# A change to a kernel

A Trainium2 kernel in raw Bass. Each change is traced through the code before it is run; then its result is given, and at the end why.

## The inputs

From the reference program:

~~~python
D_MODEL = 1024
BATCH = 1
SEQ = 256
DEPTH = 1
DEC_BATCH = 8
DEC_SEQ = 4
PAST_LEN = 2048
PAGE_SIZE = 128
D_MIX = D_MODEL
GLA_WIDTH = D_MIX // 2
GLA_HEADS = 4
GLA_DV = GLA_WIDTH // GLA_HEADS
GLA_KDIM = GLA_WIDTH // 2
GLA_DK = GLA_KDIM // GLA_HEADS
GLA_LOWRANK = 16
GLA_NORMALIZER = 16.0
HGRN_WIDTH = D_MIX - GLA_WIDTH
HGRN_EXPAND = 128
HGRN_HEADS = HGRN_WIDTH // HGRN_EXPAND
HGRN_DK = HGRN_EXPAND
HGRN_FDIM = HGRN_HEADS * HGRN_DK
HGRN_DV = HGRN_WIDTH // HGRN_HEADS
D_IN = 2 * GLA_KDIM + 2 * GLA_WIDTH + GLA_LOWRANK + 2 * HGRN_FDIM + 2 * HGRN_WIDTH
CHUNK = 64
N_EXPERTS = 32
TOP_K = 4
D_FF = D_MODEL
SWIGLU_LIMIT = 7.0
SWIGLU_ALPHA = 1.702
MOE_BLOCK = 128
PLE_DIM = 256
EPS = 1e-6
kernel_name = 'hymba_gla_hgrn2_moe_ple_step'
_drawn_inputs = setup_inputs
def setup_inputs(seed: int = 0) -> dict:
    key = jax.random.key(seed)
    ks = jax.random.split(key, 25)
    f32 = jnp.float32
    def nrm(k, shape, scale):
        return jax.random.normal(k, shape, f32) * scale
    return {
        'x_prompt': nrm(ks[0], (BATCH, SEQ, D_MODEL), 1.0),
        'x_sample': nrm(ks[1], (DEC_BATCH, DEC_SEQ, D_MODEL), 1.0),
        'p_prompt': nrm(ks[2], (DEPTH, BATCH, SEQ, PLE_DIM), 1.0),
        'p_sample': nrm(ks[3], (DEPTH, DEC_BATCH, DEC_SEQ, PLE_DIM), 1.0),
        'state_gla': nrm(ks[4], (DEPTH, DEC_BATCH, GLA_HEADS, GLA_DK, GLA_DV), 0.5),
        'state_hgrn': nrm(ks[5], (DEPTH, DEC_BATCH, HGRN_HEADS, HGRN_DK, HGRN_DV), 0.5),
        'g_mix': 1.0 + nrm(ks[6], (DEPTH, D_MODEL), 0.1),
        'w_in': nrm(ks[7], (DEPTH, D_MODEL, D_IN), D_MODEL ** -0.5),
        'w_gk2': nrm(ks[8], (DEPTH, GLA_LOWRANK, GLA_KDIM), GLA_LOWRANK ** -0.5),
        'b_gk2': nrm(ks[9], (DEPTH, GLA_KDIM), 0.1),
        'gn_gla': 1.0 + nrm(ks[10], (DEPTH, GLA_DV), 0.1),
        'lb_logits': nrm(ks[11], (DEPTH + 1, HGRN_FDIM), 0.1),
        'gn_hgrn': 1.0 + nrm(ks[12], (DEPTH, HGRN_DV), 0.1),
        'w_out': nrm(ks[13], (DEPTH, D_MIX, D_MODEL), D_MIX ** -0.5),
        'g_ffn': 1.0 + nrm(ks[14], (DEPTH, D_MODEL), 0.1),
        'w_router': nrm(ks[15], (DEPTH, D_MODEL, N_EXPERTS), D_MODEL ** -0.5),
        'b_router': nrm(ks[16], (DEPTH, N_EXPERTS), 0.01),
        'w_gu': nrm(ks[17], (DEPTH, N_EXPERTS, D_MODEL, 2 * D_FF), D_MODEL ** -0.5),
        'b_gu': nrm(ks[18], (DEPTH, N_EXPERTS, 2 * D_FF), 0.02),
        'w_dn': nrm(ks[19], (DEPTH, N_EXPERTS, D_FF, D_MODEL), D_FF ** -0.5),
        'b_dn': nrm(ks[20], (DEPTH, N_EXPERTS, D_MODEL), 0.02),
        'g_ple': 1.0 + nrm(ks[21], (DEPTH, D_MODEL), 0.1),
        'w_ple_gate': nrm(ks[22], (DEPTH, D_MODEL, D_MODEL), D_MODEL ** -0.5),
        'w_ple_proj': nrm(ks[23], (DEPTH, PLE_DIM, D_MODEL), PLE_DIM ** -0.5),
        'g_final': 1.0 + nrm(ks[24], (D_MODEL,), 0.1),
    }
def setup_inputs(seed=0):
    import zlib
    import numpy as np
    out = dict(_drawn_inputs(seed))
    spreads = {}
    factors = {'b_gu': 6.013, 'b_dn': 6.925, 'g_ple': 3.56}
    for name, (base, spread) in spreads.items():
        noise = np.random.default_rng([zlib.crc32(name.encode()), seed]).standard_normal(out[name].shape)
        drawn = base * np.exp(spread * noise) if base else spread * noise
        out[name] = __import__('jax').numpy.asarray(drawn.astype(out[name].dtype))
    for name, factor in factors.items():
        out[name] = (out[name] * factor).astype(out[name].dtype)
    return out
~~~

## The kernel

This version passes the check below. Parts that the changes do not touch are left out, as marked.

~~~python
from contextlib import ExitStack
import concourse.bass as bass
from concourse import mybir
F32 = mybir.dt.float32
I32 = mybir.dt.int32
U32 = mybir.dt.uint32
ALU = mybir.AluOpType
ACT = mybir.ActivationFunctionType
AX_X = mybir.AxisListType.X
P = 128
BANK = 512
EPS = 1e-6
SLOTS = 64
SWIGLU_LIMIT = 7.0
# ... lines 15 to 20 left out
    def add(self, ins):
        self.n += 1
        ins.then_inc(self.sem, 1)
    def wait(self):
        self.eng.wait_ge(self.sem, self.base + self.n)
def build(nc, io, out):
    D = io["x_prompt"].shape[2]
    L = io["x_prompt"].shape[1]
    SB, SL = io["x_sample"].shape[:2]
    S = SB * SL
    T = L + S
    E = io["w_router"].shape[2]
    FF = io["w_dn"].shape[2]
# ... lines 34 to 38 left out
    KF = FF // P
    TT = L // P
    NT = TT + 1
# ... lines 42 to 47 left out
    assert GV == HV == HK == P and GK * 2 == P and L == TT * P and S == 32 and BANK >= T
# ... lines 49 to 64 left out
    GU_UNITS, DN_UNITS = KD // 2, 2
    UNITS = GU_UNITS + DN_UNITS
    ROWS_GU, ROWS_DN = D // P // GU_UNITS, FF // P // DN_UNITS
    UCOLS = ROWS_GU * 2 * FF
    UHALF = UCOLS // 2
    assert UCOLS == ROWS_DN * D and ROWS_GU == 2 and ROWS_DN == 4 and UHALF == 2 * FF
    with ExitStack() as ctx:
# ... lines 72 to 119 left out
        gbuf, ubuf, sbuf, hidT, xrow, yrow = (blk[:, i * bc:(i + 1) * bc] for i in range(6))
        y2 = [blk[:, (4 + 2 * i) * bc:(6 + 2 * i) * bc] for i in range(2)]
        assert 8 * bc <= WSLOTS * KD * P and KF == KD and bc == BANK == D // 2 == FF // 2
        tok = sb("tok", [P, NT, D])
# ... lines 124 to 127 left out
        QUAD = 4
        assert E % QUAD == 0 and KD * QUAD * SLOTS <= min(KD * T, 2 * SB * P)
        xsT = [v[:, 0:KD * QUAD * SLOTS].rearrange("p (c x s) -> p c x s", c=KD, x=QUAD)
# ... lines 131 to 148 left out
        squares = tok[:].rearrange("p t d -> p (t d)")[:, 0:KD * T].rearrange("p (c t) -> p c t", t=T)
# ... lines 150 to 153 left out
        v_smp = tok[:, TT, 0:2 * P].rearrange("p (i v) -> p i v", i=2)
# ... lines 155 to 181 left out
        assert FF == D and P == 4 * E and D == 4 * E * 8 and NT * P >= T
        bgu = sb("bgu", [P, 2 * BANK])
# ... lines 184 to 196 left out
        selg = sb("selg", [P, NT, QUAD, SLOTS])
        assert QUAD * SLOTS == 2 * TOPK * E
# ... lines 199 to 201 left out
        memb = sb("memb", [P, NT, E])
        rankp = sb("rankp", [P, NT, E])
        cnt_f = sb("cnt_f", [1, E + 1])
        cnt_i = sb("cnt_i", [1, E + 1], I32)
        sel = sb("sel", [P, NT, QUAD, SLOTS])
        selT = lnbuf
        ps = ctx.enter_context(nc.psum_tensor("ps", [P, 8, BANK], F32))
# ... lines 209 to 289 left out
        xn_done = sem("xn_done")
        xn_copied = sem("xn_copied")
# ... lines 292 to 296 left out
        rank_done = sem("rank_done")
        cnt_ready = sem("cnt_ready")
        u_loaded = [sem(f"u_loaded{i}") for i in range(UNITS + 2)]
        u_used = sem("u_used")
        sel_ready = sem("sel_ready")
        selg_ready = sem("selg_ready")
        bias_ready = sem("bias_ready")
        tok_zeroed = sem("tok_zeroed")
        rows_zeroed = sem("rows_zeroed")
        xg_done = sem("xg_done")
        xs_copied = sem("xs_copied")
        gate_ready = sem("gate_ready")
        up_ready = sem("up_ready")
# ... lines 310 to 336 left out
        ov_cb_done = sem("ov_cb_done")
        ov_added = sem("ov_added")
        pg_done = sem("pg_done")
        pg_sig = sem("pg_sig")
        out_copied = [sem(f"out_copied{t}") for t in range(NT)]
        out_stored = sem("out_stored")
        block = ctx.enter_context(nc.Block())
        LOOP_G = 5
        LATE = LOOP_G * G
        Z_BANK = (0, 0, 0, 4, 0)
        SQ0 = 2
        SQ_LAST = SQ0 + KD + KD // 2
        SUM_BANK = (7, 0, 7)
        P_BANK = (0, 1, 5, 0, 1, 0, 1, 0)
# ... lines 351 to 368 stand in the diff
        U_ALL = E * UNITS
        def unit_src(e, c):
            if c < GU_UNITS:
                n = ROWS_GU * P
                return io["w_gu"][0, e, c * n:(c + 1) * n, :].rearrange("(p k) n -> p (k n)", k=ROWS_GU)
            c, n = c - GU_UNITS, ROWS_DN * P
            return io["w_dn"][0, e, c * n:(c + 1) * n, :].rearrange("(p k) n -> p (k n)", k=ROWS_DN)
        V_SLOT, H_ONCE, S_ONCE = range(UNITS, UNITS + 3)
        places = [ring[:, c * UCOLS:(c + 1) * UCOLS] for c in range(UNITS)] + [late_pair[:], blk[:, 0:UCOLS]]
        slots = [(v[:, 0:UHALF], v[:, UHALF:UCOLS]) for v in places]
        slots.append((s0[:].rearrange("p i b v -> p (i b v)"), acc[:].rearrange("p c t -> p (c t)")[:, 0:UHALF]))
        place_loaded = u_loaded[0:UNITS + 1] + [w_loaded[0], state_loaded[0]]
        earlier_loads = {V_SLOT: 1, H_ONCE: NG + 1, S_ONCE: 1}
        FIRST = (3, 4, 5, H_ONCE, 0, 1, 2, V_SLOT, S_ONCE)
        LOADS = (3, 4, 5, 0, 1, 2, H_ONCE, V_SLOT, S_ONCE)
        assert FIRST.index(H_ONCE) < GU_UNITS and FIRST.index(S_ONCE) <= 2 * GU_UNITS
# ... lines 385 to 395 left out
        slot_of, before, turn = [], [], []
# ... lines 397 to 415 left out
        def most_rows(eng):
            eng.wait_ge(cnt_ready, 1)
            return eng.value_load(cnt_i[0:1, E:E + 1], min_val=0, max_val=T)
        def overflow_blocks(eng, most, body, after=None):
# ... lines 420 to 441 left out
        def _(sp):
# ... lines 443 to 456 left out
            sp.dma_start(tok[:, 0, :], io["x_prompt"][0, 0:P, :]).then_inc(x0_loaded, 16)
# ... lines 458 to 492 left out
            for i in LOADS:
# ... lines 494 to 506 left out
                load_first(FIRST.index(i))
# ... lines 508 to 538 left out
            def store_half(t, half):
                sp.wait_ge(out_copied[t], half + 1)
                sp.dma_start(out[0][0, t * P:(t + 1) * P, half * BANK:(half + 1) * BANK], tok[:, t, half * BANK:(half + 1) * BANK]) \
# ... lines 542 to 546 left out
            sp.dma_start(out[1].rearrange("b l d -> (b l) d"), tok[0:S, TT, :]).then_inc(out_stored, 16)
            sp.wait_ge(out_stored, 16 * 5)
        @block.gpsimd
        def _(pool):
# ... lines 551 to 566 left out
            for q in range(P // E):
                half = q // 2
                pool.dma_start(bgu[q * E:(q + 1) * E, :].rearrange("e (b f) -> e b f", b=2),
                               io["b_gu"][0].rearrange("e (b f) -> e b f", b=2)[:, :, half * BANK:(half + 1) * BANK]) \
# ... lines 571 to 599 left out
            pool.memset(rankp[:], 0.0).then_inc(rows_zeroed, 1)
# ... lines 601 to 609 left out
            pool.memset(tok[32:64, TT, :], 0.0).then_inc(tok_zeroed, 1)
            pool.wait_ge(tok_zeroed, 1)
            pool.memset(tok[64:P, TT, :], 0.0).then_inc(tok_zeroed, 1)
        @block.scalar
        def _(act):
            lk = Links(act, act_link)
            act.dma_start(tok[:, 1, :], io["x_prompt"][0, P:2 * P, :]).then_inc(x_loaded, 16)
            act.dma_start(tok[0:S, TT, :], io["x_sample"].rearrange("b l d -> (b l) d")).then_inc(x_loaded, 16)
            load_vec_rows(act, VEC_PARTS[4:])
            for c in range(KD):
                act.wait_ge(xg0_ready, c + 1)
                act.copy(hT[:, c, :], ps[:, c, 0:T]).then_inc(xT_copied, 1)
# ... lines 622 to 648 left out
            act.copy(r1T[:], ps[:, 7, 0:T]).then_inc(r1_copied, 1)
# ... lines 650 to 653 left out
            def copy_groups(g0, g1):
                for g in range(g0, g1):
                    for j in range(G):
                        act.wait_ge(z_done, g * G + j + 1)
                        act.copy(z[:, g * G + j, :], ps[:, Z_BANK[g] + j, 0:T]).then_inc(z_copied, 1)
# ... lines 659 to 676 left out
            def copy_late(i, bank):
                act.wait_ge(z_done, LATE + i + 1)
                act.copy(z[:, LATE + i, :], ps[:, bank, 0:T]).then_inc(z_copied, 1)
# ... lines 680 to 691 left out
            def copy_heads(*heads):
                for h in heads:
                    act.wait_ge(o_done, h + 1)
                    act.copy(o_raw[:, h, :], ps[:, O_BANK[h], 0:T]).then_inc(o_copied, 1)
# ... lines 696 to 707 left out
                act.activation(squares[:, c, :], hT[:, c, :], ACT.Square).then_inc(sq_ready, 1)
            inv_rms(1)
            act.wait_ge(rc_done, 1)
            act.copy(rcol[:, 0:TT], ps[:, 0, 0:TT * P:P]).then_inc(rc_copied, 1)
            act.copy(rcol[0:S, TT:NT], ps[0:S, 0, TT * P:TT * P + 1]).then_inc(rc_copied, 1)
            act.wait_ge(rc_copied, 2)
            for t, (t0, n) in enumerate(tiles):
                act.wait_ge(xn_done, t + 1)
                act.activation(tok[0:n, t, :].rearrange("n (j k p) -> n j k p", k=ROWS_GU, p=P),
                               ps[0:n, XN_BANK[t]:XN_BANK[t] + 2, :].rearrange("p b n -> p (b n)")
                               .rearrange("n (j p k) -> n j k p", k=ROWS_GU, p=P), ACT.Copy,
                               scale=rcol[0:n, t:t + 1]).then_inc(xn_copied, 1)
                if t == 0:
                    act.wait_ge(pk_ready, 1)
# ... lines 722 to 733 stand in the diff
                act.wait_ge(u_used, used(e, UNITS - 1))
                to = y2[e // 2 % 2][(e % 2) * SLOTS:(e % 2 + 1) * SLOTS]
                if e < E - 1:
                    for half in range(2):
                        act.copy(to[:, half * BANK:(half + 1) * BANK], ps[half * SLOTS:(half + 1) * SLOTS, 5, :]).then_inc(yr_copied, 1)
# ... lines 739 to 758 stand in the diff
                act.wait_ge(hT_done, e + 1)
                act.copy(hidT if e < E - 1 else hid_last, ps[:, 3, :]).then_inc(hT_copied, 1)
                if e == E - 1:
# ... lines 762 to 769 stand in the diff
                    copy_gathered(1, 1)
                    copy_gathered(1, 2)
                if e >= QUAD and e + QUAD < E:
                    copy_gathered(e // QUAD + 1, e % QUAD)
                if e % 2 == 1:
                    act.wait_ge(st_done, e // 2 + 1)
                    act.copy(selT[:], ps[:, 3, 0:T]).then_inc(st_copied, 1)
                if e == 3:
                    copy_gathered(1, 3)
            copy_pp(E - 1)
            copy_rows(E - 1)
            most = most_rows(act)
            def extra_block(n, e, j):
                act.wait_ge(ov_xs_done, n + 1)
                act.copy(xrow, ps[:, 2, :]).then_inc(ov_xs_copied, 1)
                act.wait_ge(ov_xT_done, n + 1)
                act.copy(xsel, ps[:, 3, :]).then_inc(ov_xT_copied, 1)
                act.wait_ge(ov_gate, n + 1)
                act.activation(sbuf, gbuf, ACT.Sigmoid, scale=SWIGLU_ALPHA).then_inc(ov_sig, 1)
                act.wait_ge(ov_hT_done, n + 1)
                act.copy(hidT, ps[:, 4, :]).then_inc(ov_hT_copied, 1)
                act.wait_ge(ov_st_done, n + 1)
                act.copy(selT1, ps[:, 4, 0:T]).then_inc(ov_st_copied, 1)
                act.wait_ge(ov_y_done, n + 1)
                act.copy(yrow, ps[:, 5, :]).then_inc(ov_y_copied, 1)
                act.wait_ge(ov_added, n * KD + KD)
            def closing():
# ... lines 797 to 816 left out
                for half in range(2):
                    act.activation(tok[:, 0, half * BANK:(half + 1) * BANK], ps[:, 6 + half, :], ACT.Copy, scale=rcol[:, 0:1]) \
                        .then_inc(out_copied[0], 1)
                act.activation(tok[0:S, TT, 0:BANK], ps[0:S, 4, :], ACT.Copy, scale=rcol[0:S, TT:NT]).then_inc(out_copied[TT], 1)
                act.wait_ge(out_copied[0], 2)
                act.dma_start(out[0][0, 0:P, BANK:D], tok[:, 0, BANK:D]).then_inc(out_stored, 16)
# ... lines 823 to 830 left out
        def _(pe):
            def mm(o, lhsT, rhs, start, stop):
                return pe.matmul(o, lhsT, rhs, start=start, stop=stop, skip_group_check=True)
# ... lines 834 to 838 left out
            def keep_busy(bank, n):
                for i in range(n):
                    mm(ps[:, bank, BANK - P:BANK], ident[:], ident[:], True, True)
            keep_busy(KD - 1, 9)
            pe.wait_ge(x0_loaded, 16)
            def turn_x(c, t):
                t0, n = tiles[t]
                return pe.transpose(ps[:, c, t0:t0 + n], tok[0:n, t, c * P:(c + 1) * P], ident[0:n, 0:n])
            for c in range(KD - 1):
                turn_x(c, 0)
            keep_busy(KD - 1, 3)
# ... lines 850 to 859 left out
            def project_chunk(j, a, base=0):
                for c in range(KD):
                    if a is acc and j == 0:
                        pe.wait_ge(xg0_ready, c + 1)
                    ins = mm(ps[:, base + j, 0:T], wst[:, j, c, :], a[:, c, :], c == 0, c == KD - 1)
                ins.then_inc(z_done, 1)
            for j in range(G):
# ... lines 867 to 869 left out
                if j == 1:
                    pe.wait_ge(consts_ready, 2)
                    pe.wait_ge(sq_summed, 1)
                    mm(ps[:, SUM_BANK[0], 0:T], ones[:], squares[:, 0, :], True, True).then_inc(ss_ready, 1)
                if j == G - 2:
# ... lines 875 to 877 left out
                    for c in range(KD):
                        q = slice((c % 4) * 32, (c % 4 + 1) * 32)
                        ins = mm(ps[q, 7, 0:T], r1w[:, c, :], aT[:, c, :], c < 4, c >= 4)
                    ins.then_inc(r1_done, 1)
            pe.wait_ge(r1_copied, 1)
            for u in range(PAIRS):
                ins = mm(ps[:, 5 + u, 0:T], gk2[:, u * P:(u + 1) * P], r1T[:], True, True)
# ... lines 885 to 900 left out
            def late_product(i, bank, c):
                if c == 0:
                    pe.wait_ge(w_loaded[i % G], 16 * (LOOP_G + i // G + 1))
                ins = mm(ps[:, bank, 0:T], wst[:, i % G, c, :], aT[:, c, :], c == 0, c == KD - 1)
                if c == KD - 1:
                    ins.then_inc(z_done, 1)
            def project_late(i, bank):
                for c in range(KD):
                    late_product(i, bank, c)
# ... lines 910 to 915 left out
            for i in range(2):
                for j in range(4):
                    ins = mm(ps[j * S:(j + 1) * S, 4, i * P:(i + 1) * P], e_end[:, unit(4 * i + j), L:T], ident[:], True, True)
# ... lines 919 to 928 left out
            for i in range(2):
                for j in range(4):
                    ins = mm(ps[j * S:(j + 1) * S, 4, i * P:(i + 1) * P], z[:, Z_V + 4 * i + j, L:T], ident[:], True, True)
# ... lines 932 to 934 left out
            for u in range(PAIRS):
                for t in range(TT):
                    for i in range(2):
                        mm(ps[:, 2 * u + i, t * P:(t + 1) * P], e_k[dk(i), u, t * P:(t + 1) * P],
                           qr_pad[dk(i), u, i, t * P:(t + 1) * P], True, True)
                for i in range(2):
                    r = slice((2 * u + i) * S, (2 * u + i + 1) * S)
                    mm(ps[r, 2 * u + i, L:T], e_k[dk(i), u, L:T], qr_pad[dk(i), u, i, L:T], True, True).then_inc(att_done, 1)
            for h in range(GH, HEADS):
                b, u = h % 4, unit(h)
                pe.wait_ge(att_masked, h - 3)
                for t in range(TT):
                    mm(ps[:, b, t * P:(t + 1) * P], e_k[:, u, t * P:(t + 1) * P], e_q[:, u, t * P:(t + 1) * P], True, True)
                r = slice((h % 4) * S, (h % 4 + 1) * S)
                mm(ps[r, b, L:T], e_k[:, u, L:T], e_q[:, u, L:T], True, True).then_inc(att_done, 1)
            pe.wait_ge(z_copied, LATE + 2)
            k = 0
            for u in range(KU):
                v0 = 2 * u * P if u < PAIRS else (GH + u - PAIRS) * P
                for t in range(TT):
# ... lines 955 to 958 left out
                    for i in range(2 if u < PAIRS else 1):
                        m = dk(i) if u < PAIRS else slice(0, P)
                        for half in range(2):
                            r, b = slice(half * CHUNK, (half + 1) * CHUNK), u_place(k, half)
                            ins = mm(ps[m, b, 0:P], kend_tok[r, t, u * P + m.start:u * P + m.stop],
                                     tok[r, t, v0 + i * P:v0 + (i + 1) * P], True, True)
# ... lines 965 to 972 left out
            for i in range(2):
# ... lines 974 to 977 left out
                for half in range(2):
                    for j in range(4):
                        h = 4 * i + j
                        ins = mm(ps[j * S:(j + 1) * S, 2 * i + half, :], q_decayed(h)[:, L:T],
                                 states[unit(h)].rearrange("p b v -> p (b v)")[:, half * BANK:(half + 1) * BANK], True, True)
                ins.then_inc(si_done, 1)
            def head_intra(h):
                b = O_BANK[h]
                r = slice((h % 4) * S, (h % 4 + 1) * S)
                for t in range(TT):
                    mm(ps[:, b, t * P:(t + 1) * P], tok[:, t, h * P:(h + 1) * P], att[:, h, t * P:(t + 1) * P], t == 0, False)
                mm(ps[:, b, L:T], v_smp[r, h // 4, :], att[r, h, L:T], False, False)
            def head_inter(h, n):
                r = dk(h % 2) if h < GH else slice(0, P)
                mm(ps[:, O_BANK[h], n * CHUNK:(n + 1) * CHUNK], s_hist[r, unit(h), n - 1, :],
                   q_decayed(h)[r, n * CHUNK:(n + 1) * CHUNK], False, False)
            def head_samples(h):
                mm(ps[:, O_BANK[h], L:T], smp[:, h // 4, :], ident[:, (h % 4) * S:(h % 4 + 1) * S], False, True).then_inc(o_done, 1)
            def state_products(half):
                for j in range(HH):
                    r = slice(j * S, (j + 1) * S)
                    ins = mm(ps[:, 4 + j, :], kend_smp[r, 1, :],
                             vmask[r, 1, half * 4:half * 4 + 4, :].rearrange("p b v -> p (b v)"), True, True)
                ins.then_inc(su_done, 1)
            def head_sums(i):
                for h in range(4 * i, 4 * i + 4):
                    pe.wait_ge(osq_ready, h + 1)
                    pe.wait_ge(o_copied, h + 1)
                    mm(ps[:, O_SUMS[i] + h % 4, 0:T], ones[:], osq[:, h, :], True, True).then_inc(oss_ready, 1)
            pe.wait_ge(s_ready, 1)
            pe.wait_ge(vm_ready, 2)
            for half in range(2):
                for h in range(GH):
                    r, k = slice(h * S, (h + 1) * S), slice((h % 2) * GK, (h % 2 + 1) * GK)
                    ins = mm(ps[k, 4 + 2 * (h // 2) + half, :], kend_smp[r, 0, k],
# ... lines 1013 to 1046 left out
            def halves(bank, lhsT, rhs0, rhs1, start, stop):
                mm(ps[0:SLOTS, bank, :], lhsT, rhs0, start, stop)
                return mm(ps[SLOTS:P, bank, :], lhsT, rhs1, start, stop)
            def stream_chunk(c):
                pe.wait_ge(sq_ready, SQ0 + c + 1)
                pe.wait_ge(xg_ready, c + 1)
                ins = mm(ps[E:2 * E, SUM_BANK[1], 0:T], ones[:, 0:E], squares[:, c, :], c == 0, c == KD - 1)
                if c == KD - 1:
                    ins.then_inc(ss_ready, 1)
                ins = mm(ps[0:E, 1, 0:T], w_rt[:, c, :], aT[:, c, :], c == 0, c == KD - 1)
# ... lines 1057 to 1064 left out
            def project_out(c, h0, h1):
                for h in range(h0, h1):
                    if c == 0:
                        pe.wait_ge(o_ready, h + 1)
                    ins = mm(ps[:, out_bank(c), 0:T], out_weights(c, h), acc[:, h, :], h == 0, h == HEADS - 1)
                return ins
            def rows_chunk(c, t):
                t0, n = tiles[t]
                return pe.transpose(ps[0:n, XN_BANK[t] + c // 4, (c % 4) * P:(c % 4 + 1) * P], aT[:, c, t0:t0 + n], ident[:])
# ... lines 1074 to 1106 left out
            ins.then_inc(xn_done, 1)
            def add_bias():
                for b, half in ((0, 0), (1, 1), (0, 1), (1, 0)):
                    r = slice(half * SLOTS, (half + 1) * SLOTS)
                    mm(ps[r, b, :], ehot[r], bgu[r, b * BANK:(b + 1) * BANK], True, False)
            pe.wait_ge(bgu_loaded, 16 * 4)
            pe.wait_ge(lgs_ready, 2)
            pe.wait_ge(rc_copied, 2)
            pe.wait_ge(bias_ready, 1)
            add_bias()
            pe.wait_ge(xn_copied, 1)
            keep_busy(XN_BANK[0], 3)
            pe.wait_ge(memb_ready, 1)
            for t, (t0, n) in enumerate(tiles):
# ... lines 1121 to 1158 stand in the diff
                        ins = mm(ps[:, 2, c * w:(c + 1) * w], tok[:, t, (4 * i + c) * P:(4 * i + c + 1) * P],
                                 sel[:, t, HALF_Q:QUAD].rearrange("p x s -> p (x s)"), t == 0, t == NT - 1)
                ins.then_inc(xg_done, 1)
            def combine(p, c, bank):
                ins = mm(ps[:, bank, 0:T], y2[p % 2][:, c * P:(c + 1) * P], selT[:], True, p != BIAS_PAIR)
                if p == BIAS_PAIR:
                    if c == 2:
                        pe.wait_ge(bdn_loaded, 16 * 4)
                    r = slice(c // 2 * E, (c // 2 + 1) * E)
                    ins = mm(ps[:, bank, 0:T], b_dn[r, (c % 2) * P:(c % 2 + 1) * P], gateT[r, :], False, True)
                return ins
            def combine_half(p, half):
                pe.wait_ge(yr_copied, 4 * p + 4)
                pe.wait_ge(st_copied, p + 1)
# ... lines 1173 to 1175 left out
                if k:
                    pe.wait_ge(rows_added, k - 1)
                if half and p < PAIRS_E - 2:
                    pe.wait_ge(yr_copied, 4 * p + 6)
                if p == 0 and half == 0:
                    pe.wait_ge(gateT_copied, 4)
                for i in (2, 3, 0, 1):
                    if i == 0 and k:
                        pe.wait_ge(rows_added, k)
                    ins = combine(p, 4 * half + i, CB_BANK[i])
                    if i % 2:
                        ins.then_inc(cb_done, 1)
            def gate_up(e, c):
                if c % ROWS_GU == 0:
# ... lines 1190 to 1202 stand in the diff
            def hid_cols(k):
                return ubuf.rearrange("p (f k) -> p k f", k=ROWS_DN)[:, k, :]
            def turn_hidden(e):
                pe.wait_ge(hid_ready, e + 1)
                if e >= 2:
                    pe.wait_ge(st_copied, e // 2)
                for k in range(ROWS_DN):
                    ins = pe.transpose(ps[:, 3, k * P:(k + 1) * P], hid_cols(k), ident[:])
                ins.then_inc(hT_done, 1)
            def down(e):
                pe.wait_ge(hT_copied, e + 1)
                if 0 < e < E - 1:
                    pe.wait_ge(yr_copied, 2 * e)
                rows = hidT if e < E - 1 else hid_last
                if e >= 2:
                    pe.wait_ge(rows_added, 2 * (e - 2) + 1 if e < LAST_SLOT else CB_ALL - 1)
                for c in range(DN_UNITS):
                    wait_weights(pe, e, GU_UNITS + c)
                    for k in range(ROWS_DN):
                        if k == ROWS_DN // 2 and nth[e, GU_UNITS + c] == U_ALL - 1:
                            pe.wait_ge(state_loaded[2], 16 * 2)
                        x0 = k * P + c * SLOTS
                        w, w0 = weights(e, GU_UNITS + c, k // 2), (k % 2) * D
                        ins = halves(ROW_BANK[e], rows[:, x0:x0 + SLOTS], w[:, w0:w0 + BANK], w[:, w0 + BANK:w0 + D],
                                     c == 0 and k == 0, c == DN_UNITS - 1 and k == ROWS_DN - 1)
                    ins.then_inc(u_used, 1)
                    if c == 0 and e == E - 2:
                        turn_hidden(E - 1)
                    if c == 0 and PP0 <= e < PP0 + KD:
                        i = e - PP0
                        if i == 0:
                            pe.wait_ge(u_used, last_use[S_ONCE] + 1)
# ... lines 1235 to 1264 stand in the diff
                    ahead, later = (2 * j,), (2 * j + 1,)
                else:
                    ahead, later = (), ()
                for c in ahead:
                    gather_chunk(g + 1, c)
                if 2 <= e <= LAST_SLOT:
                    combine_half(e // 2 - 1, e % 2)
                if e == LAST_SLOT:
                    combine_half(e // 2 - 1, 1)
                for c in later:
                    gather_chunk(g + 1, c)
                if e % 2 == 1:
                    pe.wait_ge(selg_ready, g + 1)
                    pe.wait_ge(hT_copied, e + 1)
# ... lines 1279 to 1284 left out
            def extra_block(n, e, j):
# ... lines 1286 to 1291 left out
                for t, (t0, m) in enumerate(tiles):
                    ins = halves(2, sel[0:m, t, 0, :], tok[0:m, t, 0:D // 2], tok[0:m, t, D // 2:D], t == 0, t == NT - 1)
# ... lines 1294 to 1300 left out
                for c in range(KD):
# ... lines 1302 to 1305 left out
                    for b in range(2):
                        w0 = c * UHALF + b * FF
                        ins = halves(b, xsel[:, x0:x0 + SLOTS], ring[:, w0:w0 + BANK], ring[:, w0 + BANK:w0 + FF], False, c == KD - 1)
# ... lines 1309 to 1318 left out
                for c in range(DN_UNITS):
                    j = GU_UNITS + c
                    pe.wait_ge(u_loaded[j], n * 16 + 16 * (turn[last_use[j]] + 1))
                    for k in range(ROWS_DN):
                        x0 = k * P + c * SLOTS
                        w0 = j * UCOLS + k * D
                        ins = halves(5, hidT[:, x0:x0 + SLOTS], ring[:, w0:w0 + BANK], ring[:, w0 + BANK:w0 + D],
# ... lines 1326 to 1329 left out
                for c in range(KD):
# ... lines 1331 to 1334 left out
                    mm(ps[:, 6, 0:T], yrow[r, x0:x0 + P], selT1[r, :], True, True).then_inc(ov_cb_done, 1)
                pe.wait_ge(ov_added, n * KD + KD)
            def closing(reloads):
# ... lines 1338 to 1357 left out
                def final_sums(c, start, stop):
                    for t, (t0, n) in enumerate(tiles):
                        ins = mm(ps[0:n, 1, t:t + 1], squares[:, c, t0:t0 + n], ones[:, 0:1], start and t == 0, stop)
                    return ins
                for c in range(KD):
                    if c >= 2:
                        pe.wait_ge(pg_scaled, (0, 0, 0, 1, 2, 4, 5, 6)[c])
                    for k in range(KD):
# ... lines 1366 to 1369 left out
                        ins = mm(ps[:, P_BANK[c], 0:T], pg_slots[k // 2][:, (k % 2) * D + c * P:(k % 2) * D + (c + 1) * P], aT[:, k, :], k == 0, k == KD - 1)
                    ins.then_inc(pg_done, 1)
                    if c == 1:
                        pe.wait_ge(sq_summed, 2)
                        mm(ps[:, SUM_BANK[2], 0:T], ones[:], squares[:, 0, :], True, True).then_inc(ss_ready, 1)
# ... lines 1375 to 1393 left out
        def _(dve):
# ... lines 1395 to 1493 left out
            for t in range(TT):
                dve.wait_ge(vt_done, t + 1)
                dve.tensor_copy(tok[:, t, :], ps[:, 2 * t:2 * t + 2, :].rearrange("p b n -> p (b n)")).then_inc(v_copied, 1)
# ... lines 1497 to 1549 left out
            for half in range(2):
                dve.wait_ge(su_done, 2 + half)
                for j in range(HH):
                    st = states[PAIRS + j][:, half * 4:half * 4 + 4, :]
                    dve.tensor_tensor(st, st, ps[:, 4 + j, :].rearrange("p (s v) -> p s v", v=P), ALU.add).then_inc(su_used, 1)
                if half == 0:
                    dve.wait_ge(sig_ready, 4)
                    g1 = z[:, Z_G1:Z_G1 + GH, :]
                    lk.add(dve.tensor_tensor(g1, g1, acc[:, 0:GH, :], ALU.mult))
                    lk.wait()
            for h in range(HEADS // 2):
                head_norm(h)
            dve.wait_ge(sig_ready, 5)
            for h in range(HEADS // 2, HEADS):
# ... lines 1564 to 1573 stand in the diff
            dve.wait_ge(bgu_loaded, 16 * 4)
            dve.wait_ge(rows_zeroed, 1)
            for c in range(KD):
                dve.wait_ge(h_done, c + 1)
                dve.tensor_tensor(hT[:, c, :], hT[:, c, :], ps[:, 4 + (c if c < 4 else c % 2), 0:T], ALU.add).then_inc(h_ready, 1)
                dve.wait_ge(h_ready, c + 1)
                dve.tensor_scalar(aT[:, c, :], hT[:, c, :], vecT[:, V_FFN + c:V_FFN + c + 1], None, ALU.mult).then_inc(xg_ready, 1)
            dve.wait_ge(lg_done, 1)
            dve.tensor_copy(lgs, ps[0:E, 1, 0:T]).then_inc(lgs_ready, 1)
            dve.wait_ge(small_loaded, 16 * 2)
            dve.wait_ge(lg_done, 2)
            dve.wait_ge(rc_copied, 2)
            for t, (t0, n) in enumerate(tiles):
                ins = dve.scalar_tensor_tensor(logit[0:n, t, :], ps[0:n, 1, t * E:(t + 1) * E], rcol[0:n, t:t + 1], b_rt[0:n, :],
# ... lines 1588 to 1597 left out
                .then_inc(pk_ready, 1)
            lk.wait()
            lk.add(dve.tensor_scalar(idxf[:], idx8[:, :, 0:TOPK], 1.0, None, ALU.add))
            lk.wait()
            lk.add(dve.tensor_tensor(onehot.rearrange("p t k e -> p (t k) e"),
                                     iota1[:, 0:E].unsqueeze(1).to_broadcast([P, NT * TOPK, E]),
                                     idxf[:].rearrange("p t k -> p (t k)").unsqueeze(2).to_broadcast([P, NT * TOPK, E]), ALU.is_equal))
            lk.wait()
            lk.add(dve.tensor_tensor(gated[:, :, 0:2, :], onehot[:, :, 0:2, :], onehot[:, :, 2:4, :], ALU.add))
            lk.wait()
            dve.tensor_tensor(memb[:], gated[:, :, 0, :], gated[:, :, 1, :], ALU.add).then_inc(memb_ready, 1)
            dve.wait_ge(pk_exp, 1)
            lk.add(dve.tensor_reduce(psum_k[:, :, 0:1], pk[:], AX_X, ALU.add))
            lk.wait()
# ... lines 1612 to 1627 stand in the diff
            lk.wait()
            dve.tensor_copy(cnt_i[:], cnt_f[:]).then_inc(cnt_ready, 1)
            lk.add(dve.tensor_tensor(gated.rearrange("p t k e -> p (t k) e"), onehot.rearrange("p t k e -> p (t k) e"),
                                     pk[:].rearrange("p t k -> p (t k)").unsqueeze(2).to_broadcast([P, NT * TOPK, E]), ALU.mult))
            lk.wait()
            dve.tensor_reduce(gate_e[:], gated.rearrange("p t k e -> p t e k"), AX_X, ALU.add).then_inc(gate_done, 1)
            dve.tensor_tensor(sel[:, :, HALF_Q:QUAD], iota1[:, 0:SLOTS].unsqueeze(1).unsqueeze(1).to_broadcast([P, NT, HALF_Q, SLOTS]),
                              rankp[:, :, HALF_Q:QUAD].unsqueeze(3).to_broadcast([P, NT, HALF_Q, SLOTS]),
                              ALU.is_equal).then_inc(sel_ready, 1)
            def select(g):
                dve.tensor_tensor(sel[:], iota1[:, 0:SLOTS].unsqueeze(1).unsqueeze(1).to_broadcast([P, NT, QUAD, SLOTS]),
                                  rankp[:, :, g * QUAD:(g + 1) * QUAD].unsqueeze(3).to_broadcast([P, NT, QUAD, SLOTS]),
                                  ALU.is_equal).then_inc(sel_ready, 1)
# ... lines 1641 to 1645 left out
                a = hT[:, 4 * half + 2:4 * half + 4, :]
                dve.tensor_tensor(a, a, ps[:, CB_BANK[2]:CB_BANK[2] + 2, 0:T], ALU.add).then_inc(rows_added, 1)
                dve.wait_ge(cb_done, k + 2)
                a = hT[:, 4 * half:4 * half + 2, :]
                dve.tensor_tensor(a, a, ps[:, CB_BANK[0]:CB_BANK[0] + 2, 0:T], ALU.add).then_inc(rows_added, 1)
            for e in range(E):
                if e % QUAD == 0:
                    g = e // QUAD
                    if g:
                        dve.wait_ge(st_done, 2 * g)
                    dve.wait_ge(sel_ready, sel_made(g))
                    dve.wait_ge(gate_done, 1)
                    dve.tensor_tensor(selg[:], sel[:], gate_e[:, :, e:e + QUAD].unsqueeze(3).to_broadcast([P, NT, QUAD, SLOTS]),
                                      ALU.mult).then_inc(selg_ready, 1)
# ... lines 1660 to 1677 stand in the diff
                if e == LAST_SLOT:
                    add_half(e // 2 - 1, 1)
            dve.wait_ge(u_used, U_ALL)
            dve.tensor_copy(y2[(PAIRS_E - 1) % 2][SLOTS:P, BANK:D], ps[SLOTS:P, ROW_BANK[E - 1], :]).then_inc(last_copied, 1)
            most = most_rows(dve)
            def extra_block(n, e, j):
                dve.wait_ge(selg_ready, E // QUAD)
                dve.wait_ge(hid_ready, E)
                dve.wait_ge(rows_added, CB_ALL)
                dve.wait_ge(st_done, PAIRS_E)
                slot = iota1[:, bass.ds(j * SLOTS, SLOTS)]
                dve.tensor_tensor(sel[:, :, 0, :], slot.unsqueeze(1).to_broadcast([P, NT, SLOTS]),
                                  rankp[:, :, bass.ds(e, 1)].to_broadcast([P, NT, SLOTS]), ALU.is_equal).then_inc(ov_chain, 1)
                dve.wait_ge(ov_chain, n * 4 + 1)
                dve.tensor_copy(ehot[:], pick[:, bass.ds(e, 1)].to_broadcast([P, SLOTS])).then_inc(ov_sel, 1)
                for a, b, m in ((0, TT, P), (TT, NT, S)):
                    ins = dve.tensor_tensor(selg[0:m, a:b, 0:2, :], sel[0:m, a:b, 0, :].unsqueeze(2).to_broadcast([m, b - a, 2, SLOTS]),
# ... lines 1695 to 1698 left out
                dve.tensor_scalar(gbuf, ps[:, 0, :], SWIGLU_LIMIT, None, ALU.min).then_inc(ov_gate, 1)
                dve.tensor_scalar(ubuf, ps[:, 1, :], -SWIGLU_LIMIT, SWIGLU_LIMIT, ALU.max, ALU.min).then_inc(ov_chain, 1)
                dve.wait_ge(ov_chain, n * 4 + 2)
                dve.scalar_tensor_tensor(ubuf, ubuf, 1.0, gbuf, ALU.add, ALU.mult).then_inc(ov_chain, 1)
                dve.wait_ge(ov_chain, n * 4 + 3)
                dve.wait_ge(ov_sig, n + 1)
                dve.tensor_tensor(ubuf, ubuf, sbuf, ALU.mult).then_inc(ov_hid, 1)
# ... lines 1706 to 1712 left out
            def closing():
# ... lines 1714 to 1754 left out
                for half in range(2):
                    dve.tensor_scalar(tok[:, 1, half * BANK:(half + 1) * BANK], ps[:, 2 + half, :], rcol[:, 1:2], None, ALU.mult) \
                        .then_inc(out_copied[1], 1)
                dve.tensor_scalar(tok[0:S, TT, BANK:D], ps[0:S, 5, :], rcol[0:S, TT:NT], None, ALU.mult).then_inc(out_copied[TT], 1)
# ... lines 1759 to 1768 left out
def kernel(**inputs):
# ... lines 1770 to 1774 left out
    for name in _INS:
        a = np.ascontiguousarray(inputs[name])
        arrays[f"in_{name}"] = a
        io[name] = nc.dram_tensor(f"in_{name}", a.shape, mybir.dt.from_np(a.dtype), kind="ExternalInput").ap()
# ... lines 1779 to 1785 left out
~~~

## The check

Each version is built for the chip and then run in the instruction-level simulator with its race detector on. The run must end, and the outputs must be finite and agree with the reference within bounds. A version can fail by a data race, a semaphore race, a deadlock, NaN or inf, wrong values, a read of memory that it has not written, or a refusal by the build. The simulator fills memory that was never written with NaN and refuses most reads of bytes that still belong to an earlier tile.

## Change 1, to the kernel above

~~~diff
--- before.py
+++ after.py
@@ -351,18 +351,20 @@
         O_BANK = (2, 3, 2, 3, 2, 3, 2, 3)
         O_SUMS = (4, 0)
         XN_BANK = (2, 6, 4)
-        RANK_BANK = 3
+        RANK_BANK = (3, 2, 2)
         COUNT_BANK = 7
         CB_BANK = (6, 7, 4, 5)
         LAST_BANK = (0, 6, 2, 4)
-        XG_BANK = (2, 3, 6, 7)
+        XG_BANK = 6
         PAIRS_E = E // 2
         BIAS_PAIR = PAIRS_E // 2
         HALF_Q = QUAD // 2
+        def gu_bank(e, b):
+            return (XG_BANK if e == 1 else 0) + b
         def u_place(k, half):
             return (4, 6, 2)[k % 3] + half
         def gathered(g, j):
-            return j + 1 if g == 0 else QUAD * g + 2 + j + 1
+            return QUAD * g + j + 1
         def sel_made(g):
             return NT + 1 + g
         CB_ALL = (PAIRS_E - 1) * (KD // 2)
@@ -722,12 +724,14 @@
                     act.activation(pk[:], pk[:], ACT.Exp).then_inc(pk_exp, 1)
             def copy_gathered(g, j):
                 act.wait_ge(xg_done, gathered(g, j))
-                n = HALF_Q if g == 0 else QUAD
-                bank = XG_BANK[j] if g == 0 else 2
-                act.copy(xsT[g % 2][:, 2 * j:2 * j + 2, 0:n, :], ps[:, bank, 0:2 * n * SLOTS].rearrange("p (c x s) -> p c x s", c=2, x=n)) \
+                act.copy(xsT[g % 2][:, 2 * j:2 * j + 2, :, :], ps[:, 2, :].rearrange("p (c x s) -> p c x s", c=2, x=QUAD)) \
+                    .then_inc(xs_copied, 1)
+            def copy_first(i):
+                act.wait_ge(xg_done, i + 1)
+                act.copy(xsT[0][:, 4 * i:4 * i + 4, 0:HALF_Q, :], ps[:, XG_BANK + i, :].rearrange("p (c x s) -> p c x s", c=4, x=HALF_Q)) \
                     .then_inc(xs_copied, 1)
             def copy_second(i):
-                act.wait_ge(xg_done, QUAD + i + 1)
+                act.wait_ge(xg_done, 3 + i)
                 act.copy(xsT[0][:, 4 * i:4 * i + 4, HALF_Q:QUAD, :], ps[:, 2, :].rearrange("p (c x s) -> p c x s", c=4, x=HALF_Q)) \
                     .then_inc(xs_copied, 1)
             def copy_rows(e):
@@ -739,20 +743,22 @@
                 else:
                     for n0 in (0, BANK // 2):
                         act.copy(to[:, n0:n0 + BANK // 2], ps[0:SLOTS, ROW_BANK[e], n0:n0 + BANK // 2]).then_inc(yr_copied, 1)
-            for j in range(QUAD):
-                copy_gathered(0, j)
+            for i in range(2):
+                copy_first(i)
             def copy_pp(e):
                 if PP0 <= e < PP0 + KD:
                     act.wait_ge(pp_done, e - PP0 + 1)
                     act.copy(acc[:, e - PP0, :], ps[:, 4, 0:T]).then_inc(pp_copied, 1)
             for e in range(E):
+                if e == HALF_Q:
+                    copy_second(1)
                 act.wait_ge(gate_ready, e + 1)
                 act.activation(sbuf, gbuf, ACT.Sigmoid, scale=SWIGLU_ALPHA).then_inc(sigm_ready, 1)
-                if e == 0:
+                if e == HALF_Q:
                     act.wait_ge(gateT_done, 1)
                     for q in range(P // E):
                         act.copy(gateT[q * E:(q + 1) * E, :], ps[0:E, 4, 0:T]).then_inc(gateT_copied, 1)
-                else:
+                if e:
                     copy_pp(e - 1)
                     if e < E - 1:
                         copy_rows(e - 1)
@@ -762,8 +768,6 @@
                     copy_rows(e - 1)
                 if e == 0:
                     copy_second(0)
-                if e == 1:
-                    copy_second(1)
                 if e == 2:
                     copy_gathered(1, 0)
                 if e == 3:
@@ -1121,38 +1125,40 @@
                 for s in range(t + 1):
                     m = tiles[s][1]
                     lhs = upper[0:m, 0:n] if s == t else ones[0:m, 0:n]
-                    ins = mm(ps[0:n, RANK_BANK, t * E:(t + 1) * E], lhs, memb[0:m, s, :], s == 0, s == t)
-            ins.then_inc(rank_done, 1)
-            pe.wait_ge(xn_copied, TT)
+                    ins = mm(ps[0:n, RANK_BANK[t], t * E:(t + 1) * E], lhs, memb[0:m, s, :], s == 0, s == t)
+                if t != 1:
+                    ins.then_inc(rank_done, 1)
             for s, (_, m) in enumerate(tiles):
                 ins = mm(ps[0:1, COUNT_BANK, 0:E], ones[0:m, 0:1], memb[0:m, s, :], s == 0, s == NT - 1)
             ins.then_inc(rank_done, 1)
-            keep_busy(XN_BANK[1], 6)
             pe.wait_ge(xn_copied, NT)
             pe.wait_ge(tok_zeroed, 2)
             pe.wait_ge(rows_zeroed, 1)
+            def gather_first(i):
+                if i == 1:
+                    pe.wait_ge(cnt_ready, 1)
+                w = HALF_Q * SLOTS
+                for t in range(NT):
+                    pe.wait_ge(sel_ready, t + 1)
+                    for c in range(4):
+                        ins = mm(ps[:, XG_BANK + i, c * w:(c + 1) * w], tok[:, t, (4 * i + c) * P:(4 * i + c + 1) * P],
+                                 sel[:, t, 0:HALF_Q].rearrange("p x s -> p (x s)"), t == 0 and c == 0, t == NT - 1)
+                ins.then_inc(xg_done, 1)
             def gather_chunk(g, c):
                 j = c // 2
                 if c % 2 == 0:
-                    if g:
-                        pe.wait_ge(xs_copied, gathered(g, j) - 1)
-                    if j == 0 and g:
+                    pe.wait_ge(xs_copied, gathered(g, j) - 1)
+                    if j == 0:
                         pe.wait_ge(sel_ready, sel_made(g))
-                    if j == XG_BANK.index(COUNT_BANK) and g == 0:
-                        pe.wait_ge(cnt_ready, 1)
-                bank = XG_BANK[j] if g == 0 else 2
-                n = HALF_Q if g == 0 else QUAD
-                w = n * SLOTS
+                w = QUAD * SLOTS
                 for t in range(NT):
-                    if g == 0 and c == 0:
-                        pe.wait_ge(sel_ready, t + 1)
-                    ins = mm(ps[:, bank, (c % 2) * w:(c % 2 + 1) * w], tok[:, t, c * P:(c + 1) * P],
-                             sel[:, t, 0:n].rearrange("p x s -> p (x s)"), t == 0, t == NT - 1)
+                    ins = mm(ps[:, 2, (c % 2) * w:(c % 2 + 1) * w], tok[:, t, c * P:(c + 1) * P],
+                             sel[:, t].rearrange("p x s -> p (x s)"), t == 0, t == NT - 1)
                 if c % 2 == 1:
                     ins.then_inc(xg_done, 1)
             def gather_second(i):
                 pe.wait_ge(sel_ready, NT + 1)
-                pe.wait_ge(xs_copied, QUAD + i)
+                pe.wait_ge(xs_copied, 2 + i)
                 w = HALF_Q * SLOTS
                 for c in range(4):
                     for t in range(NT):
@@ -1190,13 +1196,15 @@
                     wait_weights(pe, e, c // ROWS_GU)
                 if e and c == 0:
                     pe.wait_ge(bias_ready, 1 + 2 * e)
-                if e % QUAD == 0 and c % 2 == 0:
+                if e == 0 and c % 4 == 0:
+                    pe.wait_ge(xs_copied, 1 + c // 4)
+                if e and e % QUAD == 0 and c % 2 == 0:
                     pe.wait_ge(xs_copied, gathered(e // QUAD, c // 2))
-                if e == HALF_Q and c == 0:
-                    pe.wait_ge(xs_copied, QUAD + 2)
+                if e == HALF_Q and c % 4 == 0:
+                    pe.wait_ge(xs_copied, 3 + c // 4)
                 for b in range(2):
                     w, w0 = weights(e, c // ROWS_GU, c % ROWS_GU), b * FF
-                    ins = halves(b, xsT[e // QUAD % 2][:, c, e % QUAD, :], w[:, w0:w0 + BANK], w[:, w0 + BANK:w0 + FF],
+                    ins = halves(gu_bank(e, b), xsT[e // QUAD % 2][:, c, e % QUAD, :], w[:, w0:w0 + BANK], w[:, w0 + BANK:w0 + FF],
                                  False, c == KD - 1)
                 if c % ROWS_GU == ROWS_GU - 1:
                     ins.then_inc(u_used, 1)
@@ -1235,30 +1243,28 @@
                         for k in range(PLE // P):
                             ins = mm(ps[:, 4, 0:T], w_pp[:, k, i * P:(i + 1) * P], pT[:, k, :], k == 0, k == PLE // P - 1)
                         ins.then_inc(pp_done, 1)
-            for c in range(3):
-                gather_chunk(0, c)
+            for i in range(2):
+                gather_first(i)
             for e in range(E):
                 g, j = e // QUAD, e % QUAD
                 for c in range(KD):
                     gate_up(e, c)
-                    if e == 0 and c in (0, 1, 3):
-                        for k in (3,) if c == 0 else (4, 5) if c == 1 else (6, 7):
-                            gather_chunk(0, k)
                     if e == QUAD and c in (1, 3):
                         gather_chunk(1, 6 + c // 2)
-                if e == 0:
+                    if e == 1 and c == 3:
+                        turn_hidden(0)
+                        gather_second(0)
+                    if e == HALF_Q and c == 3:
+                        gather_second(1)
+                if e == HALF_Q:
                     pe.wait_ge(gate_done, 1)
                     for t, (t0, n) in enumerate(tiles):
                         ins = pe.transpose(ps[0:E, 4, t0:t0 + n], gate_e[0:n, t, :], ident[0:n, 0:n])
                     ins.then_inc(gateT_done, 1)
                 if e:
                     down(e - 1)
-                if e == 0:
-                    gather_second(0)
-                if e < E - 1:
+                if 0 < e < E - 1:
                     turn_hidden(e)
-                if e == 1:
-                    gather_second(1)
                 if e < QUAD:
                     ahead, later = ((), (), (0, 1), (2, 3))[e], ((), (), (), (4, 5))[e]
                 elif g + 1 < E // QUAD:
@@ -1564,10 +1570,13 @@
                 head_norm(h)
             dve.wait_ge(o_ready, HEADS)
             def seed(e):
-                dve.wait_ge(gate_ready, e)
-                dve.wait_ge(up_ready, 2 * e - 1)
+                if e == 1:
+                    dve.wait_ge(xs_copied, 2)
+                else:
+                    dve.wait_ge(gate_ready, e)
+                    dve.wait_ge(up_ready, 2 * e - 1)
                 for b in range(2):
-                    dve.stream_shuffle(ps[:, b, :], bgu[:, b * BANK:(b + 1) * BANK], [e] * 32).then_inc(bias_ready, 1)
+                    dve.stream_shuffle(ps[:, gu_bank(e, b), :], bgu[:, b * BANK:(b + 1) * BANK], [e] * 32).then_inc(bias_ready, 1)
             lk.add(dve.tensor_tensor(pick[:], ident[:, 0:E], ident[:, SLOTS:SLOTS + E], ALU.add))
             lk.wait()
             dve.tensor_copy(ehot[:], pick[:, 0:1].to_broadcast([P, SLOTS])).then_inc(bias_ready, 1)
@@ -1612,16 +1621,16 @@
             lk.add(dve.reciprocal(psum_k[:, :, 1:2], psum_k[:, :, 0:1]))
             lk.wait()
             lk.add(dve.tensor_tensor(pk[:], pk[:], psum_k[:, :, 1:2].to_broadcast([P, NT, TOPK]), ALU.mult))
-            dve.wait_ge(rank_done, 1)
             for t, (t0, n) in enumerate(tiles):
-                lk.add(dve.scalar_tensor_tensor(rankp[0:n, t, :], ps[0:n, RANK_BANK, t * E:(t + 1) * E], 1.0, memb[0:n, t, :],
+                if t < 2:
+                    dve.wait_ge(rank_done, t + 1)
+                lk.add(dve.scalar_tensor_tensor(rankp[0:n, t, :], ps[0:n, RANK_BANK[t], t * E:(t + 1) * E], 1.0, memb[0:n, t, :],
                                                 ALU.add, ALU.mult))
-            lk.wait()
-            for t in range(NT):
+                lk.wait()
                 dve.tensor_tensor(sel[:, t, 0:HALF_Q], iota1[:, 0:SLOTS].unsqueeze(1).to_broadcast([P, HALF_Q, SLOTS]),
                                   rankp[:, t, 0:HALF_Q].unsqueeze(2).to_broadcast([P, HALF_Q, SLOTS]),
                                   ALU.is_equal).then_inc(sel_ready, 1)
-            dve.wait_ge(rank_done, 2)
+            dve.wait_ge(rank_done, 3)
             lk.add(dve.tensor_copy(cnt_f[:, 0:E], ps[0:1, COUNT_BANK, 0:E]))
             lk.wait()
             lk.add(dve.tensor_reduce(cnt_f[:, E:E + 1], cnt_f[:, 0:E], AX_X, ALU.max))
@@ -1660,18 +1669,20 @@
                 if e == HALF_Q or e >= QUAD and e % QUAD == 0 and e + QUAD < E:
                     g = e // QUAD
                     dve.wait_ge(selg_ready, g + 1)
-                    dve.wait_ge(xg_done, gathered(g, QUAD - 1) if g else QUAD + 2)
+                    dve.wait_ge(xg_done, gathered(g, QUAD - 1) if g else 4)
                     select(g + 1)
+                if e == 0:
+                    seed(1)
                 dve.wait_ge(u_used, used(e, GU_UNITS - 1))
-                dve.tensor_scalar(gbuf, ps[:, 0, :], SWIGLU_LIMIT, None, ALU.min).then_inc(gate_ready, 1)
-                dve.tensor_scalar(ubuf, ps[:, 1, :], -SWIGLU_LIMIT, SWIGLU_LIMIT, ALU.max, ALU.min).then_inc(up_ready, 1)
+                dve.tensor_scalar(gbuf, ps[:, gu_bank(e, 0), :], SWIGLU_LIMIT, None, ALU.min).then_inc(gate_ready, 1)
+                dve.tensor_scalar(ubuf, ps[:, gu_bank(e, 1), :], -SWIGLU_LIMIT, SWIGLU_LIMIT, ALU.max, ALU.min).then_inc(up_ready, 1)
                 dve.wait_ge(up_ready, 2 * e + 1)
                 dve.wait_ge(gate_ready, e + 1)
                 dve.scalar_tensor_tensor(ubuf, ubuf, 1.0, gbuf, ALU.add, ALU.mult).then_inc(up_ready, 1)
                 dve.wait_ge(up_ready, 2 * e + 2)
                 dve.wait_ge(sigm_ready, e + 1)
                 dve.tensor_tensor(ubuf, ubuf, sbuf, ALU.mult).then_inc(hid_ready, 1)
-                if e + 1 < E:
+                if 0 < e < E - 1:
                     seed(e + 1)
                 if 2 <= e <= LAST_SLOT:
                     add_half(e // 2 - 1, e % 2)
~~~

### Trace

1. The hunks in order.
- Constants: `RANK_BANK` 3 becomes (3, 2, 2), `XG_BANK` becomes 6, `gu_bank` puts expert 1 in banks 6 and 7, and `gathered` is renumbered.
- ACT: `copy_gathered` is fixed to bank 2, `copy_first` is new for banks 6 and 7, and `copy_second` waits 3+i.
- ACT loop: `copy_second(1)` moves to the head of e=2, and the gateT copies move to e=2.
- PE routing: rank sums go to three bank entries, with `rank_done` at t=0, at t=2 and after the counts. `pe.wait_ge(xn_copied, TT)` and `keep_busy(XN_BANK[1], 6)` are removed.
- PE gathers: `gather_first` is new, and the `gather_chunk` and `gather_second` waits change.
- PE `gate_up`: waits and banks change.
- PE loop: `turn_hidden(0)`, both `gather_second` calls and the gateT transposes move.
- DVE: `seed(1)` waits on `xs_copied`, each rank tile gets its own wait, counts wait for `rank_done` 3, and gate and up are read through `gu_bank`.

2. Rank counts. For t=0, PE writes bank 3 and raises `rank_done` to 1. For t=1 and t=2 it writes bank 2, and 2 arrives after t=2. The count product gives 3. DVE waits 1 before reading bank 3, then 2 before bank 2, and 3 before bank 7. DVE's bank 3 read overlaps only PE writes to bank 2. Each `lk.wait()` precedes the `sel` of its tile. The increments come from one in-order engine, so these values are unambiguous.

3. Who used banks 2 and 3 before? `XN_BANK = (2, 6, 4)`, so tile 0 of the row transposes fills banks 2 and 3, tile 1 fills 6 and 7, and tile 2 fills 4 and 5. PE waits `xn_copied` 1 before `keep_busy(XN_BANK[0], 3)`, which frees 2 and 3. The rank writes are covered.

4. Who used bank 7 before the count product? `rows_chunk` writes `ps[0:n, XN_BANK[t] + c // 4, ...]`; at t=1, c=4 that is bank 7, partitions 0 to 127, columns 0 to 127. ACT reads it at t=1 through `ps[0:n, XN_BANK[t]:XN_BANK[t] + 2, :]` and raises `xn_copied` to 2. The new count product writes `ps[0:1, COUNT_BANK, 0:E]`, bank 7, partition 0, columns 0 to 31. The bytes overlap. The old order had `pe.wait_ge(xn_copied, TT)`, value 2, directly before it. Now `pe.wait_ge(xn_copied, NT)` comes after the product.

5. Could another wait cover that read? Before the product PE waits `bgu_loaded`, `lgs_ready` 2, `rc_copied` 2, `bias_ready` 1, `xn_copied` 1 and `memb_ready` 1. ACT does tile 0, raises `xn_copied` to 1, waits `pk_ready` 1, runs the Exp, and only then reaches tile 1. DVE raises `pk_ready`, then runs `idxf`, `onehot`, `gated` and `memb` with only its own `lk.wait()` calls, then raises `memb_ready`. It waits `pk_exp` only after that. A hidden DVE wait for `xn_copied` 2 ahead of `pk_ready` would block ACT, since ACT needs `pk_ready` before tile 1. The printed lines from `pk_ready` to `memb_ready` hold no such wait. Thus `memb_ready` says nothing about ACT's tile 1 copy.

6. The resulting schedule: after `pk_ready`, ACT has a small Exp and a 1024-column activation out of banks 6 and 7, while DVE has four small operations, followed by PE's six rank products and the count. The write and the read are unordered on every schedule and may overlap in time. The Trainium skill's PSUM page states that a TensorE write and a ScalarE read in one bank and quadrant at once are a collision, and that guarding goes by bank and quadrant. If the write lands first, `tok[0, 1, ...]` also takes counts for normalised values.

7. First gathers. In `gather_first(0)`, bank 6, `start` holds only at t=0, c=0; it clears the bits of the bank, so c=1 to 3 at t=0 overwrite and t=1, 2 accumulate. The width is 4*128=512, one bank. `xn_copied` NT precedes it, which frees bank 6. For i=1, `cnt_ready` 1 follows DVE's read of bank 7. `xg_done` becomes 1 and 2, and `copy_first` waits the same values.

8. Expert 1 banks. `seed(1)` waits `xs_copied` 2, so ACT has read banks 6 and 7. It raises `bias_ready` from 1 to 3, and `gate_up(1, 0)` waits 3. `seed(2)` writes banks 0 and 1 after DVE's own reads of expert 0, raising to 5. The first combine into 6 and 7 is at e=2, after `gate_up(2, 0)` waited `bias_ready` 5, which DVE issues after waiting `gate_ready` 2 and `up_ready` 3. Those reads are closed.

9. Does the moved second gather deadlock? In e=1 at c=3, PE runs `turn_hidden(0)` (needs `hid_ready` 1, DVE e=0) and `gather_second(0)` (needs `xs_copied` 2). ACT at e=0 copies the hidden rows, then `copy_second(0)` at `xg_done` 3 gives `xs_copied` 3. At e=2, `gate_up(2, 0)` waits 3, `gather_second(1)` waits 2+1=3 after c=3, ACT waits `xg_done` 4, and `gate_up(2, 4)` waits `xs_copied` 4. DVE `select(1)` waits `xg_done` 4. A middle trip, g=1, j=0: `gathered` is 5, `gather_chunk` waits `xs_copied` 4. The last group, g=7, j=3: 32, also consistent. No cycle appears.

10. gateT. PE transposes into bank 4 after `gate_up(2, ...)`; ACT copies at e=2 after `gateT_done`. `combine_half(0, 0)` waits `gateT_copied` 4 before bank 4 is rewritten. This closes.

11. Weighing: the semaphore arithmetic and new gathers hold. The one open access is PE's count product into bank 7 against ACT's tile 1 read, unordered on any schedule and met before the expert loop begins. Wrong values could follow from the same pair, but the race is expected to be reported first.

Verdict before the run: it fails with a data race (chance of passing: 4 in 100).

### Result

The version failed with a data race.

~~~text
PsumBankConflict: PSUM bank conflict (core 0): PE WRITE(ps) and the earlier Activation READ(ps) both use PSUM bank 7, partitions 0-31, and nothing orders them: the earlier instruction is Activation instruction #101 and engine PE is only synchronized with Activation instructions through #99.
Prior Instruction I-889 : ACT Activation wait:S[xn_done]>=2 out=[dt.float32@tok_set+1024:[[3072, 128], [1, 1024]]] in=[dt.float32@ps_set+3072:[[4096, 128], [256, 4], [1, 2], [2, 128]], 0, dt.float32@rcol_set+1:[[3, 128], [1, 1]], 0] func=ActivationFunctionType.Copy  update:S[xn_copied]++1
Current Instruction I-2213 :  PE Matmult out=[dt.float32@ps_set+3584:[[4096, 1], [1, 32]]] in=[dt.float32@memb_set:[[96, 128], [1, 32]], dt.float32@ones_set:[[128, 128], [1, 1]]] start_tensor_calc=True stop_tensor_calc=False tile_size=(128, 32) tile_position=(0, 0) 
~~~

## Trying a fix

Steps 4 to 6 found this: PE's write I-2213 is the count product in bank 7, and Activation's read #101 (I-889) is the tile 1 copy. PE is synchronized only through #99. The product needs `xn_copied` 2 directly before it; the rank products can stay earlier.

~~~diff
--- before.py
+++ after.py
@@ -1129,4 +1129,5 @@
                 if t != 1:
                     ins.then_inc(rank_done, 1)
+            pe.wait_ge(xn_copied, TT)
             for s, (_, m) in enumerate(tiles):
                 ins = mm(ps[0:1, COUNT_BANK, 0:E], ones[0:m, 0:1], memb[0:m, s, :], s == 0, s == NT - 1)
~~~

`xn_copied` reaches 2 with the tile 1 copy, so bank 7 is free before the count product. ACT needs only `xn_done` and `pk_ready` for that, and neither depends on the counts, so no cycle arises. Expert 1 accumulates onto seeds in banks 6 and 7, whose written-bits `gather_first` set across all columns. The main remaining risk is a hidden conflict in the moved gathers or in lines left out. Chance of passing: 88 in 100.

The patched version passed the check.

The pass confirms that the restored wait closes the reported conflict, and no second fault showed in the simulator; the patched version was not run on a chip. The patch cures the fault with one restored line. It gives up only the overlap of the count product with ACT's tile 1 copy: the rank products still go ahead of that wait. The try says that the product needs the wait directly before it, which is stricter than the order requires: by the printed code, moving the count product behind `pe.wait_ge(xn_copied, NT)` would order it after the copy as well. That version was not run.

## Why change 1 failed

The rule that decides the case is on the Trainium skill's PSUM page: accesses of two engines to one bank and quadrant have to be kept apart, whichever addresses they use.

Before the change, `pe.wait_ge(xn_copied, TT)` in front of the count product supplied that order.

By that page an overlap on a chip raises `PSUM_COLLISION` and can give wrong read data, so a chip is at risk whenever the two meet; that timing was not run.

The trace in hindsight. Steps 4 and 5 decided it: the removed wait of value 2, and the proof that `memb_ready` does not stand in for it.

Step 2 has one false clause: "DVE's bank 3 read overlaps only PE writes to bank 2". DVE starts that read at `rank_done` 1, and nothing holds PE back from the count product in bank 7 meanwhile. That is a different bank, so no harm follows. Step 1 says that each rank tile gets its own wait; on `rank_done` that holds only for tiles 0 and 1, and tile 2 relies on tile 1's wait for 2, as step 2 counts it.

Recounted and sound: six rank products, `bias_ready` 1, 3, 5, `xs_copied` 2, 3, 4, `gathered` 5 and 32. The patched version's pass agrees with steps 7 to 10 in the simulator. Step 5 met left-out lines but argued past them from ACT's wait on `pk_ready`.

To carry over. When a wait is removed or moved past a PSUM access, list each bank and quadrant that the access touches and find, for each, the order that puts it after every earlier access by another engine, reads and writes alike, either directly or through other semaphores; a wait placed after the access does not count.
